# A change to a kernel

A Trainium2 kernel in Tile. Each change is traced through the code before it is run; then its result is given, and at the end why.

## The inputs

From the reference program:

~~~python
D_MODEL = 1024
BATCH = 1
SEQ = 256
DEPTH = 2
HEAD_DIM = 64
N_MIXERS = 4
GROUP_WIDTH = D_MODEL // N_MIXERS
N_HEADS = GROUP_WIDTH // HEAD_DIM
ROPE_THETA = 10000.0
EPS = 1e-6
Q_BLOCK = 128
NEG_INF = -1e30
NSA_CMP_LEN = 32
NSA_CMP_STRIDE = 16
NSA_SLC_LEN = 64
NSA_TOP_N = 16
NSA_WINDOW = 512
NSA_FORCED_LOCAL = 2
DIFF_HALF = HEAD_DIM // 2
MLSTM_CHUNK = 64
MLSTM_CONV = 4
DILATED_PATTERNS = ((128, 1), (512, 4), (2048, 16))
DILATED_PAD = 2048
D_FF = ((8 * D_MODEL + 3 * 256 - 1) // (3 * 256)) * 256
IN_SPLITS = (
    GROUP_WIDTH,
    HEAD_DIM, HEAD_DIM,
    HEAD_DIM, HEAD_DIM,
    HEAD_DIM, HEAD_DIM,
    3 * N_HEADS,
    GROUP_WIDTH, GROUP_WIDTH, GROUP_WIDTH,
    GROUP_WIDTH, GROUP_WIDTH,
    N_HEADS, N_HEADS, GROUP_WIDTH,
    GROUP_WIDTH, GROUP_WIDTH, GROUP_WIDTH,
)
D_IN = sum(IN_SPLITS)
kernel_name = 'hybrid_nsa_diff_mlstm_dilated_trunk'
_drawn_inputs = setup_inputs
def setup_inputs(seed: int = 0) -> dict:
    key = jax.random.key(seed)
    k = jax.random.split(key, 20)
    f32 = jnp.float32
    def normal(kk, shape, scale):
        return jax.random.normal(kk, shape, f32) * scale
    def gain(kk, shape):
        return 1.0 + 0.02 * jax.random.normal(kk, shape, f32)
    forget_bias = jnp.linspace(3.0, 6.0, N_HEADS, dtype=f32)
    mlstm_gate_b = jnp.stack([normal(k[10], (DEPTH, N_HEADS), 0.1),
                              forget_bias + normal(k[11], (DEPTH, N_HEADS), 0.1)], axis=1)
    return {
        'x': normal(k[0], (BATCH, SEQ, D_MODEL), 1.0),
        'norm_mix': gain(k[1], (DEPTH, D_MODEL)),
        'w_in': normal(k[2], (DEPTH, D_MODEL, D_IN), D_MODEL ** -0.5),
        'nsa_cmp_pos': normal(k[3], (DEPTH, 2, NSA_CMP_LEN, HEAD_DIM), 0.1),
        'nsa_cmp_w': normal(k[4], (DEPTH, 2, NSA_CMP_LEN * HEAD_DIM, HEAD_DIM), (NSA_CMP_LEN * HEAD_DIM) ** -0.5),
        'diff_lambda': normal(k[5], (DEPTH, 4, DIFF_HALF), 0.1),
        'diff_norm': gain(k[6], (DEPTH, HEAD_DIM)),
        'mlstm_conv_w': normal(k[7], (DEPTH, MLSTM_CONV, GROUP_WIDTH), MLSTM_CONV ** -0.5),
        'mlstm_conv_b': normal(k[8], (DEPTH, GROUP_WIDTH), 0.02),
        'mlstm_wq': normal(k[9], (DEPTH, N_HEADS, HEAD_DIM, HEAD_DIM), HEAD_DIM ** -0.5),
        'mlstm_wk': normal(k[12], (DEPTH, N_HEADS, HEAD_DIM, HEAD_DIM), HEAD_DIM ** -0.5),
        'mlstm_gate_b': mlstm_gate_b,
        'mlstm_norm': gain(k[13], (DEPTH, GROUP_WIDTH)),
        'w_out': normal(k[14], (DEPTH, D_MODEL, D_MODEL), D_MODEL ** -0.5),
        'norm_ffn': gain(k[15], (DEPTH, D_MODEL)),
        'w_gate': normal(k[16], (DEPTH, D_MODEL, D_FF), D_MODEL ** -0.5),
        'w_up': normal(k[17], (DEPTH, D_MODEL, D_FF), D_MODEL ** -0.5),
        'w_down': normal(k[18], (DEPTH, D_FF, D_MODEL), D_FF ** -0.5),
        'norm_final': gain(k[19], (D_MODEL,)),
    }
def setup_inputs(seed=0):
    import zlib
    import numpy as np
    out = dict(_drawn_inputs(seed))
    spreads = {}
    factors = {'diff_norm': 4.89,
     'mlstm_conv_b': 4.437,
     'mlstm_norm': 7.387,
     'norm_ffn': 2.781,
     'norm_final': 7.98,
     'nsa_cmp_pos': 3.115}
    for name, (base, spread) in spreads.items():
        noise = np.random.default_rng([zlib.crc32(name.encode()), seed]).standard_normal(out[name].shape)
        drawn = base * np.exp(spread * noise) if base else spread * noise
        out[name] = jnp.asarray(drawn.astype(out[name].dtype))
    for name, factor in factors.items():
        out[name] = (out[name] * factor).astype(out[name].dtype)
    return out
~~~

## The kernel

This version passes the check below. Parts that the changes do not touch are left out, as marked.

~~~python
import math
from contextlib import ExitStack
import numpy as np
import concourse.bass as bass
import concourse.tile as tile
from concourse import mybir
from concourse._compat import with_exitstack
F32 = mybir.dt.float32
F32R = mybir.dt.float32r
BF = mybir.dt.bfloat16
AF = mybir.ActivationFunctionType
OP = mybir.AluOpType
AX = mybir.AxisListType
PSUM = bass.MemoryType.PSUM
P = 128
SEQ = 256
D = 1024
NH = 4
HD = 64
KB = D // P
D_IN = 2964
D_FF = 2816
# ... lines 23 to 28 stand in the diff
            ag=(640, 12), bq=(652, 256), bk=(908, 256), bv=(1164, 256), cu=(1420, 256), cv=(1676, 256),
            ci=(1932, 4), cf=(1936, 4), co=(1940, 256), dq=(2196, 256), dk=(2452, 256), dv=(2708, 256))
_ORDER = ['aq', 'ks', 'kw', 'kc', 'vc', 'vs', 'vw', 'ag', 'ci', 'cf', 'cu', 'cv', 'co',
          'bq', 'bk', 'dq', 'dk', 'bv', 'dv']
COL = {}
_c = 0
for _n in _ORDER:
    COL[_n] = _c
    _c += _SRC[_n][1]
CHUNKS = [(c, min(512, D_IN - c)) for c in range(0, D_IN, 512)]
FSEG = [(0, 256)] + [(256 + 512 * i, 512) for i in range(5)]
GORD = [0, 2, 1, 3]
_KC = dict(cos64=128, sin64=128, cos32=64, sin32=64, mdiag=128, moff=128, cadd=30, c01=30, bdk=2, bd60=4, sel=64)
KOFF = {}
_c = 0
for _n, _w in _KC.items():
    KOFF[_n] = _c
    _c += _w
KCOLS = _c
_KB = dict(ident=128, causal=256, mdil=256, causalT=128)
BOFF = {}
_c = 0
for _n, _w in _KB.items():
    BOFF[_n] = _c
# ... lines 53 to 60 stand in the diff
    par = ctx.enter_context(tc.tile_pool(name="par", bufs=2))
    wp = ctx.enter_context(tc.tile_pool(name="wp", bufs=2))
    work = ctx.enter_context(tc.tile_pool(name="work", bufs=1))
    sm = ctx.enter_context(tc.tile_pool(name="sm", bufs=2))
    ps = ctx.enter_context(tc.tile_pool(name="ps", bufs=1, space=PSUM))
    def mmbank(name):
        return ps.tile([P, 512], F32, name=name, tag="mm", bufs=4)
    def aux(name):
        return ps.tile([P, 512], F32, name=name, tag="aux", bufs=3)
    def pvbank(name):
        return ps.tile([P, 512], F32, name=name, tag="pv", bufs=1)
    xs = const.tile([P, 2, D], F32, name="xs")
# ... lines 73 to 81 stand in the diff
        return kbt[:, BOFF[n]:BOFF[n] + _KB[n]]
    bigp = ctx.enter_context(tc.tile_pool(name="bigp", bufs=1))
    cur = {}
    slot = [0]
    def t4():
# ... lines 87 to 94 stand in the diff
        return work.tile([P, NH, HD], F32, name=name, tag="w256", bufs=4)
    def halves(name):
        return [work.tile([P, 2, SEQ], F32R, name=name + str(i), tag="aT", bufs=12) for i in range(2)]
    nhalf = const.tile([P, 8], F32, name="nhalf")
    V.memset(nhalf, -0.5)
    uT = const.tile([P, 2, 260], F32, name="uT")
    G.memset(uT[:, :, 0:3], 0.0)
    v1c = const.tile([P, 2, NH, HD + 1], F32, name="v1c")
    v1d = const.tile([P, 2, NH, HD + 1], F32, name="v1d")
    for v in (v1c, v1d):
        G.memset(v[:, :, :, HD:HD + 1], 1.0)
# ... lines 106 to 132 stand in the diff
        V.tensor_tensor(out=lp, in0=d['lamv'][:, 0:4:2, :], in1=d['lamv'][:, 1:4:2, :], op=OP.mult)
        V.tensor_reduce(out=ls, in_=lp, op=OP.add, axis=AX.X)
        le = par.tile([P, 2], F32, name="le")
        S.activation(le, ls, AF.Exp)
        d['nlam'] = par.tile([P, 1], F32, name="nlam")
        V.scalar_tensor_tensor(out=d['nlam'], in0=le[:, 1:2], scalar=-lam_init, in1=le[:, 0:1],
                               op0=OP.add, op1=OP.subtract)
        d['subg'] = par.tile([P, HD], F32, name="subg")
        V.tensor_scalar(d['subg'], d['dnorm'], 1.0 - lam_init, None, op0=OP.mult)
        d['hgh'] = par.tile([P, 256], F32, name="hgh")
        V.tensor_scalar(d['hgh'], d['mnorm'], 0.5, None, op0=OP.mult)
        return d
    def weight_unit(src):
        n = src.shape[-1]
# ... lines 147 to 155 stand in the diff
        T.matmul(acc, xh, wl, start=False, stop=False)
        T.matmul(acc, xl, wh, start=False, stop=last)
    def rstd_of(ms, shape, name):
        e = sm.tile([P] + shape, F32, name=name + "e")
        r = sm.tile([P] + shape, F32, name=name)
        n = 1
        for s in shape:
            n *= s
        G.tensor_scalar(e, ms, EPS, None, op0=OP.add)
        nh = nhalf[:, :n]
        if len(shape) == 2:
# ... lines 167 to 194 stand in the diff
        t2 = w512("rope2")[:, :n * w].rearrange("p (n w) -> p n w", n=n)
        eng.tensor_tensor(out=dst, in0=zsrc, in1=c[:, None, :].to_broadcast([P, n, w]), op=OP.mult)
        eng.tensor_tensor(out=t2[:, :, 0:hd], in0=zsrc[:, :, hd:w],
# ... lines 198 to 204 stand in the diff
        def zc(n, t, w):
            return z[:, t, COL[n]:COL[n] + w]
# ... lines 207 to 215 stand in the diff
        pv5 = pc.rearrange("p (m a q r) -> p m q a r", m=2, a=16, q=8, r=2)
        for half in range(2):
            q = slice(64 * half, 64 * half + 64)
            S.activation(ext[q, :, :, 0:16], pv5[q, :, :, :, half], AF.Copy)
        py = aux("yT")
        yv = py[:, 0:36].rearrange("p (m n) -> p m n", m=2)
        for m in range(2):
            cw = t4().rearrange("p (q n) -> p q n", q=8)
            G.dma_start(cw, cmpw[l, :, m])
            for p in range(8):
                T.matmul(yv[:, m, :], cw[:, p, :], ext[:, m, p, :], start=(p == 0), stop=(p == 7))
        ys = work.tile([P, 2, 18], F32, name="ys")
        S.activation(ys, yv, AF.Copy)
        rk = work.tile([P, NCMP], F32, name="rk")
        rv = work.tile([P, NH, NCMP], F32, name="rv")
        for half in range(2):
            q = slice(64 * half, 64 * half + 64)
            V.tensor_tensor(out=rk[q], in0=ys[q, 0, half:half + 15],
                            in1=ys[q, 0, 16 + half:17 + half].to_broadcast([64, NCMP]), op=OP.add)
# ... lines 235 to 240 left out
        V.tensor_tensor(out=kcb, in0=pk[:, None, 0:NCMP].to_broadcast([P, 2, NCMP]), in1=kc('bdk')[:, :, None].to_broadcast([P, 2, NCMP]), op=OP.mult)
        vcb = work.tile([60, NH, HD], F32, name="vcb")
        V.tensor_tensor(out=vcb, in0=heads(pk[0:60, 256:512], 4), in1=kc('bd60', 60)[:, :, None].to_broadcast([60, NH, HD]),
                        op=OP.mult)
# ... lines 245 to 249 left out
        S.activation(q0, heads(pq, 2), AF.Copy, scale=0.125)
# ... lines 251 to 257 left out
        V.tensor_scalar(gs, gs, 0.5, 0.5, op0=OP.mult, op1=OP.add)
        def m4(n):
            return kc(n).rearrange("p (t n) -> p t n", t=2)
        cs = work.tile([P, 2, NH, NCMP], F32, name="cs")
        nm = sm.tile([P, 2, NH], F32, name="cnm")
        pcv = pcs[:, 0:120].rearrange("p (t h n) -> p t h n", t=2, h=4)
        for t in range(2):
            V.tensor_tensor(out=cs[:, t], in0=pcv[:, t], in1=m4('cadd')[:, t, None, :].to_broadcast([P, NH, NCMP]),
                            op=OP.add)
        V.tensor_reduce(out=nm, in_=cs, op=OP.max, axis=AX.X)
        V.tensor_tensor(out=cs, in0=cs, in1=nm[:, :, :, None].to_broadcast([P, 2, NH, NCMP]), op=OP.subtract)
        S.activation(cs, cs, AF.Exp)
        for t in range(2):
            V.tensor_tensor(out=cs[:, t], in0=cs[:, t], in1=m4('c01')[:, t, None, :].to_broadcast([P, NH, NCMP]),
                            op=OP.mult)
        zz = sm.tile([P, 2, NH], F32, name="czz")
        V.tensor_reduce(out=zz, in_=cs, op=OP.add, axis=AX.X)
        V.tensor_scalar(zz, zz, 1e-30, None, op0=OP.max)
        V.reciprocal(out=zz, in_=zz)
        V.tensor_tensor(out=zz, in0=zz, in1=gs[:, :, 0:4], op=OP.mult)
        V.tensor_tensor(out=cs, in0=cs, in1=zz[:, :, :, None].to_broadcast([P, 2, NH, NCMP]), op=OP.mult)
        pct = aux("csT")
        for t in range(2):
            T.transpose(pct[0:60, t * P:(t + 1) * P], cs[:, t].rearrange("p h n -> p (h n)"), ident)
        cT = work.tile([60, SEQ], F32, name="cT")
        S.activation(cT, pct[0:60, 0:SEQ], AF.Copy)
        pco = aux("ocmp")
# ... lines 285 to 311 stand in the diff
                    if t == 1 or b == 0:
# ... lines 313 to 320 stand in the diff
                    for m in range(2):
                        S.activation(pm[:, b, m, 0:ns * P].rearrange("p (s k) -> p s k", s=ns), s4[:, m], AF.Exp,
                                     bias=nma[:, h, m:m + 1], accum_out=zs[:, h, m:m + 1])
                pT = t4().rearrange("p (b m s k) -> p b m s k", b=2, m=2, s=2)
                for s in range(ns):
                    pt = aux("pTa")
                    for b in range(2):
                        for m in range(2):
                            i = 2 * b + m
                            T.transpose(pt[:, i * P:(i + 1) * P], pm[:, b, m, s * P:(s + 1) * P], ident)
                    p5 = pt.rearrange("p (b m k) -> p b m k", b=2, m=2)
                    if s == 0:
                        S.activation(pT[:, :, :, s, :], p5, AF.Copy)
                    else:
                        V.tensor_copy(pT[:, :, :, s, :], p5)
                for b in range(2):
                    h = 2 * b + r
                    for m, vn in enumerate(('vs', 'vw')):
                        for s in range(ns):
# ... lines 340 to 349 left out
    def mixer_c(l, z, d, o):
        ci = COL['ci']
        gt = sm.tile([P, 2, 8], F32, name="gt")
        V.tensor_tensor(out=gt, in0=z[:, :, ci:ci + 8], in1=d['gateb'][:, None, :].to_broadcast([P, 2, 8]), op=OP.add)
        fa = sm.tile([P, 2, NH], F32, name="fa")
        S.activation(fa, gt[:, :, 4:8], AF.Abs)
        S.activation(fa, fa, AF.Exp, scale=-1.0)
        w = sm.tile([P, 2, NH], F32, name="lw")
        V.tensor_scalar(w, fa, 2.0, None, op0=OP.add)
        V.reciprocal(out=w, in_=w)
        V.tensor_tensor(out=w, in0=w, in1=fa, op=OP.mult)
        w2 = sm.tile([P, 2, NH], F32, name="lw2")
        V.tensor_tensor(out=w2, in0=w, in1=w, op=OP.mult)
        pl = sm.tile([P, 2, NH], F32, name="lpl")
        V.tensor_scalar(pl, w2, 1.0 / 15.0, None, op0=OP.mult)
        for c in (13.0, 11.0, 9.0, 7.0, 5.0, 3.0):
            V.scalar_tensor_tensor(out=pl, in0=pl, scalar=1.0 / c, in1=w2, op0=OP.add, op1=OP.mult)
        V.scalar_tensor_tensor(out=pl, in0=pl, scalar=1.0, in1=w, op0=OP.add, op1=OP.mult)
        lf = sm.tile([P, 2, NH], F32, name="lf")
        V.tensor_scalar(lf, gt[:, :, 4:8], 0.0, None, op0=OP.min)
        V.scalar_tensor_tensor(out=lf, in0=pl, scalar=-2.0, in1=lf, op0=OP.mult, op1=OP.add)
        pg = aux("gT")
        for t in range(2):
            T.transpose(pg[0:4, t * P:(t + 1) * P], lf[:, t, :], ident)
            T.transpose(pg[0:4, 256 + t * P:256 + (t + 1) * P], gt[:, t, 0:4], ident)
        rF, rG, rM = (w256("rows").rearrange("p a b -> p (a b)")[0:4] for _ in range(3))
        V.tensor_tensor_scan(out=rF, data0=ones4, data1=pg[0:4, 0:256], initial=0.0, op0=OP.mult, op1=OP.add)
# ... lines 377 to 383 stand in the diff
        for a in (nmh, nml):
            V.tensor_copy(a[:, 256:384], a[:, 128:256].bitcast(F32))
        pb = aux("gB")
        for t in range(2):
            T.transpose(pb[:, t * 8:t * 8 + 4], rG[:, t * P:(t + 1) * P], ident[0:4, 0:4])
            T.transpose(pb[:, t * 8 + 4:t * 8 + 8], rF[:, t * P:(t + 1) * P], ident[0:4, 0:4])
        gm = sm.tile([P, 2, 8], F32, name="gm")
        V.tensor_copy(gm, pb[:, 0:16].rearrange("p (t n) -> p t n", t=2))
        emt = sm.tile([P, 2, NH], F32, name="emt")
        S.activation(emt, gm[:, :, 4:8], AF.Exp, scale=-1.0)
        cu = COL['cu']
        pu = aux("uTp")
        for t in range(2):
            for b in range(2):
                T.transpose(pu[:, b * SEQ + t * P:b * SEQ + (t + 1) * P], z[:, t, cu + b * P:cu + (b + 1) * P], ident)
        S.activation(uT[:, :, 3:259], heads(pu, 2), AF.Copy)
        uc = q512("uc")
        cw = d['conv']
        for b in range(2):
            V.tensor_scalar(uc[:, b], uT[:, b, 3:259], cw[:, b, 3:4], cw[:, b, 4:5], op0=OP.mult, op1=OP.add)
            for j in (2, 1, 0):
                V.scalar_tensor_tensor(out=uc[:, b], in0=uT[:, b, j:j + 256], scalar=cw[:, b, j:j + 1], in1=uc[:, b],
                                       op0=OP.mult, op1=OP.add)
        th = q512("th")
        S.activation(th, uc, AF.Tanh, scale=0.5)
        V.scalar_tensor_tensor(out=uc, in0=th, scalar=1.0, in1=uc, op0=OP.add, op1=OP.mult)
        qk = []
        for i, sc in enumerate((1.0, 0.25 * 0.125)):
            pq = aux("qkc")
            for b in range(2):
                T.matmul(pq[:, b * SEQ:(b + 1) * SEQ], d['wqk'][:, i, b, :], uc[:, b], start=True, stop=True)
            a = q512("qkc")
            S.activation(a, heads(pq, 2), AF.Copy, scale=sc)
            qk.append(a)
        qT, kT = qk
        em = []
        for r in range(2):
            q = slice(64 * r, 64 * r + 64)
            er = heads(t4()[:, 0:768], 2)
            em.append(er)
# ... lines 424 to 431 stand in the diff
                S.activation(er[:, b, 256:384], pe[:, 256:384], AF.Exp, bias=gm[:, 1, h:h + 1])
            for st in range(2):
                n = 256 if st == 0 else 128
                pS = aux("sC")
                for b in range(2):
                    T.matmul(pS[:, b * n:(b + 1) * n], kT[q, b, st * P:(st + 1) * P], qT[q, b, 256 - n:256],
                             start=True, stop=True)
                e = er[:, :, (0 if st == 0 else 256):(256 if st == 0 else 384)]
                V.tensor_tensor(out=e, in0=heads(pS[:, 0:2 * n], 2), in1=e, op=OP.mult)
        cv = COL['cv']
        for t in range(2):
            G.tensor_copy(v1c[:, t, :, 0:HD], heads(z[:, t, cv:cv + 256], 4))
        og = q512("og")
        S.activation(og, z[:, :, COL['co']:COL['co'] + 256], AF.Tanh, scale=0.5)
        V.scalar_tensor_tensor(out=og, in0=og, scalar=1.0, in1=d['hgh'][:, None, :].to_broadcast([P, 2, 256]),
                               op0=OP.add, op1=OP.mult)
        for t in range(2):
            po = pvbank("oc")
            for h in range(NH):
                dst = po[:, h * 65:(h + 1) * 65]
# ... lines 452 to 457 left out
            p4 = heads(po[:, 0:260], 4)
# ... lines 459 to 464 left out
            sq = w256("hsq")
            S.activation(sq, hh, AF.Square, scale=0.125)
            ms = sm.tile([P, NH], F32, name="hms")
# ... lines 468 to 472 left out
    def qk_T(z, col, n, hd, scale, tag, eng):
# ... lines 474 to 481 left out
        qT = q512("qT" + tag)
        kT = q512("kT" + tag)
        S.activation(qT, heads(pq, 2), AF.Copy, scale=scale)
        V.tensor_copy(kT.rearrange("p b t -> p (b t)"), pk)
        return qT, kT
    def mixer_b(l, z, d, o):
        qT, kT = qk_T(z, COL['bq'], 16, 16, 32.0 ** -0.5, "b", G)
        for t in range(2):
            n = P * (t + 1)
            am = heads(t4(), 4)
            for i in range(2):
# ... lines 493 to 495 left out
                for c in range(2):
# ... lines 497 to 499 left out
                    sc = heads(bank[:, 0:2 * n], 2)
# ... lines 501 to 504 left out
                    for b in range(2):
                        S.activation(pmb[:, c, b, 0:n], sc[:, b], AF.Exp, bias=nmb[:, c, b:b + 1],
                                     accum_out=zb[:, c, b:b + 1])
# ... lines 508 to 514 left out
            for s in range(t + 1):
                pt = aux("aT")
# ... lines 517 to 524 left out
            p4 = heads(po[:, 0:256], 4)
            sq = w256("bsq")
# ... lines 527 to 529 left out
            ms = sm.tile([P, NH], F32, name="bms")
# ... lines 531 to 534 left out
    def mixer_d(l, z, d, o):
        qT, kT = qk_T(z, COL['dq'], 8, 32, 0.125, "d", G)
        for t in range(2):
            G.tensor_copy(v1d[:, t, :, 0:HD], heads(z[:, t, COL['dv']:COL['dv'] + 256], 4))
        for t in range(2):
# ... lines 540 to 542 left out
            for r in range(2):
                q = slice(64 * r, 64 * r + 64)
                bank = aux("sd")
                sc = heads(bank[:, 0:2 * n], 2)
                for b in range(2):
                    T.matmul(sc[:, b], qT[q, b, t * P:(t + 1) * P], kT[q, b, 0:n], start=True, stop=False)
                    T.matmul(sc[:, b], kbc('ident'), kbc('causal')[:, 0:P] if t == 0 else kbc('mdil'), start=False,
                             stop=True)
                V.tensor_reduce(out=nmd[:, r], in_=sc, op=OP.max, axis=AX.X, negate=True)
                for b in range(2):
                    S.activation(pm[:, 2 * b + r, 0:n], sc[:, b], AF.Exp, bias=nmd[:, r, b:b + 1])
            dT = t4().rearrange("p (s h k) -> p s h k", s=2, h=NH)
            for s in range(t + 1):
                pt = aux("dT")
                for h in range(NH):
                    T.transpose(pt[:, h * P:(h + 1) * P], pm[:, h, s * P:(s + 1) * P], ident)
                mul = kc('mdiag' if s == t else 'moff')
                V.tensor_tensor(out=dT[:, s], in0=heads(pt, 4), in1=mul[:, None, :].to_broadcast([P, NH, P]), op=OP.mult)
            po = pvbank("od")
            for h in range(NH):
                for s in range(t + 1):
                    T.matmul(po[:, h * 65:(h + 1) * 65], dT[:, s, h, :], v1d[:, s, h, :], start=(s == 0), stop=(s == t))
            p4 = heads(po[:, 0:260], 4)
            rz = sm.tile([P, NH], F32, name="rzd")
# ... lines 567 to 584 stand in the diff
        def finish(i, o):
            pt = aux("oT")
            for t in range(2):
                for b in range(2):
                    T.transpose(pt[:, b * SEQ + t * P:b * SEQ + (t + 1) * P], o[:, t, b * P:(b + 1) * P], ident)
            hi, lo = oT[i] = halves("oT")
            S.activation(hi, heads(pt, 2), AF.Copy)
            V.tensor_tensor(out=lo, in0=heads(pt, 2), in1=hi.bitcast(F32), op=OP.subtract)
        def group(i, f):
# ... lines 594 to 610 stand in the diff
                group(1, mixer_c)
        group(2, mixer_b)
# ... lines 613 to 635 stand in the diff
            G.tensor_scalar(rh[t], rs[t], 0.5, None, op0=OP.mult)
            G.tensor_tensor(out=r2[t], in0=rh[t], in1=rs[t], op=OP.mult)
        gT = bigp.tile([P, NFB * 2 * SEQ], F32R, name="gT", tag="big").rearrange("p (k a t) -> p k a t", a=2, k=NFB)
        off = 0
        blk = 0
        for si, (f0, fw) in enumerate(FSEG):
# ... lines 642 to 655 stand in the diff
                ua = acc[1][t] if nb == 2 else acc[0][t][:, 256:512]
                th = w512("fth")[:, 0:fw]
                S.activation(th, ga, AF.Tanh, scale=rh[t])
                V.scalar_tensor_tensor(out=th, in0=th, scalar=1.0, in1=ga, op0=OP.add, op1=OP.mult)
                V.scalar_tensor_tensor(out=th, in0=th, scalar=r2[t], in1=ua, op0=OP.mult, op1=OP.mult)
                pt = aux("gTp")
                for j in range(nk):
                    T.transpose(pt[:, j * P:(j + 1) * P], th[:, j * P:(j + 1) * P], ident)
                pv = pt[:, 0:fw].rearrange("p (j t) -> p j t", j=nk)
                hi, lo = (gT[:, blk:blk + nk, i, t * P:(t + 1) * P] for i in range(2))
# ... lines 666 to 681 stand in the diff
    def put(n, a):
        a = np.asarray(a, np.float32)
        kf[:a.shape[0], KOFF[n]:KOFF[n] + _KC[n]] = a.reshape(a.shape[0], -1)
    for dim, tag in ((64, '64'), (32, '32')):
        inv = (np.float32(1.0) / (np.float32(10000.0) ** (np.arange(0, dim, 2, dtype=np.float32) / np.float32(dim)))).astype(np.float32)
        ang = (np.arange(SEQ, dtype=np.float32)[:, None] * inv[None, :]).astype(np.float32)
        c, s = np.cos(ang), np.sin(ang)
        put('cos' + tag, np.concatenate([c, c], 1).reshape(2, P, dim).transpose(1, 0, 2))
        put('sin' + tag, np.concatenate([-s, s], 1).reshape(2, P, dim).transpose(1, 0, 2))
    i = np.arange(P)
# ... lines 692 to 696 left out
    t = np.arange(SEQ)
    ok = (np.arange(NCMP)[None, :] * 16 + 31 <= t[:, None])
    put('c01', ok.reshape(2, P, NCMP).transpose(1, 0, 2))
    put('cadd', np.where(ok, 0.0, NEG).reshape(2, P, NCMP).transpose(1, 0, 2))
# ... lines 701 to 705 left out
    put('sel', np.tile(np.eye(64), (2, 1)))
    kb = np.zeros((P, BCOLS), np.float32)
    kb[:, BOFF['ident']:BOFF['ident'] + P] = np.eye(P)
    tm = np.where(df.T >= 0, 0.0, NEG)
    kb[:, BOFF['causal']:BOFF['causal'] + 256] = np.tile(tm, (1, 2))
    kb[:, BOFF['causalT']:BOFF['causalT'] + P] = tm.T
    off = np.where(mult(df.T + P) > 0, 0.0, NEG)
    kb[:, BOFF['mdil']:BOFF['mdil'] + 256] = np.concatenate([off, tm], 1)
    return np.eye(P, dtype=np.float32), kf, kb.astype(ml_dtypes.bfloat16)
def _layout(inp):
    c = np.ascontiguousarray
    f = {k: np.asarray(v) for k, v in inp.items()}
    a = {}
    a['x'] = c(f['x'].reshape(SEQ, D))
    def blocks(w, segs):
        L, r, _ = w.shape
        w4 = w.reshape(L, r // P, P, -1).transpose(0, 2, 1, 3)
        return c(np.concatenate([w4[..., s].reshape(L, P, -1) for s in segs], axis=-1))
    order = np.concatenate([np.arange(_SRC[n][0], _SRC[n][0] + _SRC[n][1]) for n in _ORDER])
    a['w_in'] = blocks(f['w_in'][:, :, order], [slice(c0, c0 + w) for c0, w in CHUNKS])
    wo = f['w_out'].reshape(DEPTH, 4, 256, D)[:, GORD].reshape(DEPTH, D, D)
    a['w_out'] = blocks(wo, [slice(None)])
    gu = np.concatenate([f['w_gate'], f['w_up']], axis=-1)
    segs = []
    for f0, fw in FSEG:
        gi, ui = np.arange(f0, f0 + fw), np.arange(D_FF + f0, D_FF + f0 + fw)
# ... lines 732 to 759 stand in the diff
    nc = bacc.Bacc("TRN2", target_bir_lowering=False, num_devices=1)
    a = _layout(inputs)
    arrays, args = {}, []
    for n in _ARGS:
        arrays[f"in_{n}_dram"] = a[n]
        args.append(nc.dram_tensor(f"in_{n}_dram", a[n].shape, mybir.dt.from_np(a[n].dtype), kind="ExternalInput").ap())
    args.append(nc.dram_tensor("out_0_dram", (SEQ, D), F32, kind="ExternalOutput").ap())
    with tile.TileContext(nc) as tc:
        trunk(tc, *args)
    r = run_bass_kernel_spmd(nc, [arrays], core_ids=[0])
    return r.results[0]["out_0_dram"].reshape(1, SEQ, D)
~~~

## The check

Each version is built for the chip and then run in the instruction-level simulator with its race detector on. The run must end, and the outputs must be finite and agree with the reference within bounds. A version can fail by a data race, a semaphore race, a deadlock, NaN or inf, wrong values, a read of memory that it has not written, or a refusal by the build. The simulator fills memory that was never written with NaN and refuses most reads of bytes that still belong to an earlier tile. Tile gives a tile its slot at its first write; tiles of one tag take their slots in the order in which the code first writes them, while other ready work may be reordered; a deadlock over slots is found when the kernel is built.

## Change 1, to the kernel above

~~~diff
--- before.py
+++ after.py
@@ -23,6 +23,7 @@
 NFB = D_FF // P
 DEPTH = 2
 EPS = 1e-6
+SPLIT_PRIO = 400
 NCMP = 15
 NEG = -1e30
 _SRC = dict(aq=(0, 256), kc=(256, 64), vc=(320, 64), ks=(384, 64), vs=(448, 64), kw=(512, 64), vw=(576, 64),
@@ -53,8 +54,7 @@
     _c += _w
 BCOLS = _c
 @with_exitstack
-def trunk(ctx, tc, x, w_in, w_out, w_gu, w_dn, gains, gfin, cmpw, cmppos, lamv, dnorm, convp, wqk, gateb, mnorm,
-          ident_d, kf, kb, out):
+def trunk(ctx, tc, x, w_in, w_out, w_gu, w_dn, gains, gfin, cmpw, chan, rowp, ident_d, kf, kb, out):
     nc = tc.nc
     V, S, G, T = nc.vector, nc.scalar, nc.gpsimd, nc.tensor
     const = ctx.enter_context(tc.tile_pool(name="const", bufs=1))
@@ -73,9 +73,12 @@
     ident = const.tile([P, P], F32, name="ident")
     kft = const.tile([P, KCOLS], F32, name="kft")
     kbt = const.tile([P, BCOLS], BF, name="kbt")
-    S.dma_start(ident, ident_d)
-    for t in range(2):
-        S.dma_start(xs[:, t, :], x[t * P:(t + 1) * P, :])
+    gain = const.tile([P, DEPTH, 2, KB], F32, name="gain")
+    nc.sync.dma_start(ident, ident_d)
+    for h in range(2):
+        nc.sync.dma_start(xs[:, 0, h * 512:(h + 1) * 512], x[0:P, h * 512:(h + 1) * 512])
+    S.dma_start(gain, gains)
+    S.dma_start(xs[:, 1], x[P:2 * P])
     def kc(n, rows=P):
         return kft[0:rows, KOFF[n]:KOFF[n] + _KC[n]]
     def kbc(n):
@@ -87,8 +90,8 @@
         i = 2 * D_IN + slot[0] % 6 * 1024
         slot[0] += 1
         return cur['big'][:, i:i + 1024]
-    def q512(name):
-        return work.tile([P, 2, SEQ], F32, name=name, tag="q512", bufs=6)
+    def q512(name, dt=F32):
+        return work.tile([P, 2, SEQ], dt, name=name, tag="q512", bufs=6)
     def w512(name):
         return work.tile([P, 512], F32, name=name, tag="w512", bufs=4)
     def w256(name):
@@ -106,27 +109,19 @@
     def bcast(ap):
         return ap.partition_broadcast(P)
     pars = []
-    def gain_tile(src):
-        g = par.tile([P, D], F32, name="gain", bufs=1)
-        G.dma_start(g, bcast(src))
-        return g
     def load_params(l):
         d = {}
-        d['gmix'] = gain_tile(gains[l, 0])
-        d['posr'] = par.tile([P, 2, 8, 2], F32, name="posr")
-        G.dma_start(d['posr'], cmppos[l])
-        d['gateb'] = par.tile([P, 8], F32, name="gateb")
-        G.dma_start(d['gateb'], bcast(gateb[l]))
-        d['conv'] = par.tile([P, 2, 5], F32, name="conv")
-        G.dma_start(d['conv'], convp[l])
-        d['wqk'] = par.tile([P, 2, 2, P], F32, name="wqk", bufs=1)
-        G.dma_start(d['wqk'], wqk[l])
-        d['mnorm'] = par.tile([P, 256], F32, name="mnorm")
-        G.dma_start(d['mnorm'], bcast(mnorm[l]))
-        d['lamv'] = par.tile([P, 4, 32], F32, name="lamv")
-        G.dma_start(d['lamv'], bcast(lamv[l]))
-        d['dnorm'] = par.tile([P, HD], F32, name="dnorm")
-        G.dma_start(d['dnorm'], bcast(dnorm[l]))
+        ch = par.tile([P, 554], F32, name="chan")
+        nc.sync.dma_start(ch, chan[l])
+        d['posr'] = ch[:, 0:32].rearrange("p (m q c) -> p m q c", m=2, q=8)
+        d['conv'] = ch[:, 32:42].rearrange("p (b j) -> p b j", b=2)
+        d['wqk'] = ch[:, 42:554].rearrange("p (i b n) -> p i b n", i=2, b=2)
+        rw = par.tile([P, 456], F32, name="rowp")
+        nc.sync.dma_start(rw, bcast(rowp[l]))
+        d['gateb'] = rw[:, 0:8]
+        d['mnorm'] = rw[:, 8:264]
+        d['lamv'] = rw[:, 264:392].rearrange("p (a b) -> p a b", a=4)
+        d['dnorm'] = rw[:, 392:456]
         lam_init = 0.8 - 0.6 * math.exp(-0.3 * l)
         lp = par.tile([P, 2, 32], F32, name="lp")
         ls = par.tile([P, 2], F32, name="ls")
@@ -147,9 +142,10 @@
         raw = wp.tile([P, 1024], F32, name="wraw", bufs=4)
         hi = wp.tile([P, 1024], F32R, name="whi", bufs=4)
         lo = wp.tile([P, 1024], F32R, name="wlo", bufs=4)
-        nc.sync.dma_start(raw[:, :n], src)
-        S.activation(hi[:, :n], raw[:, :n], AF.Copy)
-        V.tensor_tensor(out=lo[:, :n], in0=raw[:, :n], in1=hi[:, :n].bitcast(F32), op=OP.subtract)
+        with tc.high_priority(offset=SPLIT_PRIO):
+            nc.sync.dma_start(raw[:, :n], src)
+            S.activation(hi[:, :n], raw[:, :n], AF.Copy)
+            V.tensor_tensor(out=lo[:, :n], in0=raw[:, :n], in1=hi[:, :n].bitcast(F32), op=OP.subtract)
         return hi, lo
     def product(acc, xh, xl, wh, wl, first, last):
         T.matmul(acc, xh, wh, start=first, stop=False)
@@ -167,28 +163,26 @@
             nh = nh.rearrange("p (a b) -> p a b", a=shape[0])
         G.tensor_tensor(out=r, in0=e, in1=nh, op=OP.pow)
         return r
-    def norm_in(gain, tag):
+    def norm_in(gn, tag):
         pairs = [halves("hT") for _ in range(4)]
         rs = []
         for t in range(2):
             for h in range(2):
-                xg = w512("xg")
-                V.tensor_tensor(out=xg, in0=xs[:, t, h * 512:(h + 1) * 512], in1=gain[:, h * 512:(h + 1) * 512],
-                                op=OP.mult)
                 pt = aux("xT")
                 for j in range(4):
-                    T.transpose(pt[:, j * P:(j + 1) * P], xg[:, j * P:(j + 1) * P], ident)
-                p4 = pt.rearrange("p (j t) -> p j t", j=4)
-                for i in range(2):
-                    hi, lo = (a[:, :, t * P:(t + 1) * P] for a in pairs[2 * h + i])
-                    S.activation(hi, p4[:, 2 * i:2 * i + 2], AF.Copy)
-                    V.tensor_tensor(out=lo, in0=p4[:, 2 * i:2 * i + 2], in1=hi.bitcast(F32), op=OP.subtract)
+                    k = 4 * h + j
+                    pj = pt[:, j * P:(j + 1) * P]
+                    T.transpose(pj, xs[:, t, k * P:(k + 1) * P], ident)
+                    hi, lo = (a[:, k % 2, t * P:(t + 1) * P] for a in pairs[k // 2])
+                    S.activation(hi, pj, AF.Copy, scale=gn[:, k:k + 1])
+                    V.scalar_tensor_tensor(out=lo, in0=pj, scalar=gn[:, k:k + 1], in1=hi.bitcast(F32), op0=OP.mult,
+                                           op1=OP.subtract)
             sq = work.tile([P, D], BF, name="sq", bufs=1)
             ms = sm.tile([P, 1], F32, name="ms" + tag)
             S.activation(sq, xs[:, t, :], AF.Square, scale=1.0 / 32.0, accum_out=ms)
             rs.append(rstd_of(ms, [1], f"rstd{tag}{t}"))
         return pairs, rs
-    def rope(eng, zsrc, n, hd, t, dst):
+    def rope(eng, zsrc, n, hd, t, dst, twice=()):
         c = kc('cos64' if hd == 32 else 'cos32').rearrange("p (t d) -> p t d", t=2)[:, t, :]
         s = kc('sin64' if hd == 32 else 'sin32').rearrange("p (t d) -> p t d", t=2)[:, t, :]
         w = 2 * hd
@@ -198,7 +192,13 @@
                           in1=s[:, None, 0:hd].to_broadcast([P, n, hd]), op=OP.mult)
         eng.tensor_tensor(out=t2[:, :, hd:w], in0=zsrc[:, :, 0:hd],
                           in1=s[:, None, hd:w].to_broadcast([P, n, hd]), op=OP.mult)
-        eng.tensor_tensor(out=dst, in0=dst, in1=t2, op=OP.add)
+        if not twice:
+            eng.tensor_tensor(out=dst, in0=dst, in1=t2, op=OP.add)
+        for a, b, out in twice:
+            bc = [P, b - a, 2, w]
+            eng.tensor_tensor(out=out.rearrange("p (n c w) -> p n c w", c=2, w=w),
+                              in0=dst[:, a:b, None, :].to_broadcast(bc), in1=t2[:, a:b, None, :].to_broadcast(bc),
+                              op=OP.add)
     def heads(ap, n):
         return ap.rearrange("p (n w) -> p n w", n=n)
     def mixer_a(l, z, d, o):
@@ -207,9 +207,8 @@
         pc = aux("cT")
         for m, n in enumerate(('kc', 'vc')):
             for t in range(2):
-                src = zc(n, t, 64)[:, None, :].to_broadcast([P, 2, 64])
                 dup = w256("dup").rearrange("p a b -> p (a b)")[:, 0:P]
-                G.tensor_copy(heads(dup, 2), src)
+                G.tensor_copy(heads(dup, 2), zc(n, t, 64)[:, None, :].to_broadcast([P, 2, 64]))
                 T.transpose(pc[:, m * 256 + t * P:m * 256 + (t + 1) * P], dup, ident)
         ext = work.tile([P, 2, 8, 18], F32, name="ext")
         G.tensor_copy(ext[:, :, :, 16:18], d['posr'])
@@ -285,27 +284,35 @@
         for t in range(2):
             T.matmul(pco[:, t * 256:(t + 1) * 256], cT[:, t * P:(t + 1) * P], vcb.rearrange("p h d -> p (h d)"), start=True, stop=True)
         S.activation(o, heads(pco, 2), AF.Copy)
-        pr = aux("qTr")
+        pr = [aux("qTr") for _ in range(2)]
         pkk = aux("kTr")
         for t in range(2):
             ra = w512("ra")[:, 0:384]
-            rope(G, heads(z[:, t, COL['aq']:COL['aq'] + 384], 6), 6, 32, t, heads(ra, 6))
-            rd = w256("rd").rearrange("p (a b) d -> p a b d", a=2)
-            G.tensor_copy(rd, heads(ra[:, 256:384], 2)[:, :, None, :].to_broadcast([P, 2, 2, 64]))
-            for b in range(2):
-                T.transpose(pr[:, b * SEQ + t * P:b * SEQ + (t + 1) * P], ra[:, b * P:(b + 1) * P], ident)
-                T.transpose(pkk[:, (2 * t + b) * P:(2 * t + b + 1) * P], rd[:, b].rearrange("p a b -> p (a b)"), ident)
-        qT = q512("qTa")
-        kT = q512("kTa").rearrange("p s (m k) -> p s m k", m=2)
-        S.activation(qT, heads(pr, 2), AF.Copy, scale=0.125)
-        V.tensor_copy(kT.rearrange("p s m k -> p (s m k)"), pkk)
+            qd = w512("qd")
+            kd = w256("kd").rearrange("p a b -> p (a b)")
+            rope(G, heads(z[:, t, COL['aq']:COL['aq'] + 384], 6), 6, 32, t, heads(ra, 6), ((0, 4, qd), (4, 6, kd)))
+            for h in range(NH):
+                T.transpose(pr[h // 2][:, (h % 2) * SEQ + t * P:(h % 2) * SEQ + (t + 1) * P], qd[:, h * P:(h + 1) * P],
+                            ident)
+            for m in range(2):
+                T.transpose(pkk[:, (2 * t + m) * P:(2 * t + m + 1) * P], kd[:, m * P:(m + 1) * P], ident)
+        qs = [q512("qTa", F32R) for _ in range(2)]
+        kh = q512("kTa", F32R).rearrange("p s (m k) -> p s m k", m=2)
+        kl = q512("kTa", F32R)[0:64].rearrange("p s (m k) -> p s m k", m=2)
+        for i in range(2):
+            p3 = heads(pr[i], 2)
+            S.activation(qs[i], p3, AF.Copy, scale=0.125)
+            V.scalar_tensor_tensor(out=qs[i][64:P], in0=p3[64:P], scalar=0.125, in1=qs[i][64:P].bitcast(F32),
+                                   op0=OP.mult, op1=OP.subtract)
+        k4 = pkk.rearrange("p (s m k) -> p s m k", s=2, m=2)
+        S.activation(kh, k4, AF.Copy)
+        V.tensor_tensor(out=kl, in0=k4[0:64], in1=kh[0:64].bitcast(F32), op=OP.subtract)
         for t in range(2):
             ns = t + 1
             zs = sm.tile([P, NH, 2], F32, name="zsa")
             nma = sm.tile([P, NH, 2], F32, name="nma")
             po = pvbank("oa")
             for r in range(2):
-                q = slice(64 * r, 64 * r + 64)
                 pm = t4().rearrange("p (b m k) -> p b m k", b=2, m=2)
                 for b in range(2):
                     h = 2 * b + r
@@ -313,8 +320,9 @@
                         bank = aux("sa")
                     off = 0 if t else b * 256
                     sc = bank[:, off:off + 256 * ns]
-                    T.matmul(sc, qT[q, b, t * P:(t + 1) * P], kT[q, 0:ns].rearrange("p s m k -> p (s m k)"),
-                             start=True, stop=False)
+                    qh = qs[h // 2][:, h % 2, t * P:(t + 1) * P]
+                    T.matmul(sc, qh, kh[:, 0:ns].rearrange("p s m k -> p (s m k)"), start=True, stop=False)
+                    T.matmul(sc, qh[0:64], kl[:, 0:ns].rearrange("p s m k -> p (s m k)"), start=False, stop=False)
                     T.matmul(sc[:, 256 * t:], kbc('ident'), kbc('causal'), start=False, stop=True)
                     s4 = sc.rearrange("p (s m k) -> p m s k", s=ns, m=2)
                     V.tensor_reduce(out=nma[:, h], in_=s4, op=OP.max, axis=AX.XY, negate=True)
@@ -377,7 +385,7 @@
         V.tensor_tensor(out=rG, in0=pg[0:4, 256:512], in1=rF, op=OP.subtract)
         V.tensor_tensor_scan(out=rM, data0=ones4, data1=rG, initial=0.0, op0=OP.mult, op1=OP.max)
         V.tensor_tensor(out=rF, in0=rF, in1=rM, op=OP.add)
-        nmh, nml = (work.tile([4, 384], F32R, name="nm", bufs=2) for _ in range(2))
+        nmh, nml = negm[0:4], negm[32:36]
         V.tensor_scalar(nmh[:, 0:256], rM, -1.0, None, op0=OP.mult)
         V.scalar_tensor_tensor(out=nml[:, 0:256], in0=rM, scalar=-1.0, in1=nmh[:, 0:256].bitcast(F32),
                                op0=OP.mult, op1=OP.subtract)
@@ -424,8 +432,7 @@
             for b in range(2):
                 h = 2 * b + r
                 pe = aux("eC")
-                T.matmul(pe[:, 0:384], selrow[:, h], nmh, start=True, stop=False)
-                T.matmul(pe[:, 0:384], selrow[:, h], nml, start=False, stop=False)
+                T.matmul(pe[:, 0:384], selrow[:, h], negm, start=True, stop=False)
                 for off in (0, 256):
                     T.matmul(pe[:, off:off + P], kbc('ident'), kbc('causalT'), start=False, stop=off > 0)
                 S.activation(er[:, b, 0:256], pe[:, 0:256], AF.Exp, bias=gm[:, 0, h:h + 1])
@@ -567,18 +574,21 @@
             V.reciprocal(out=rz, in_=p4[:, :, HD])
             V.tensor_tensor(out=heads(o[:, t], 4), in0=p4[:, :, 0:HD],
                             in1=rz[:, :, None].to_broadcast([P, NH, HD]), op=OP.mult)
-    S.dma_start(kft, kf)
-    S.dma_start(kbt, kb)
-    selrow = const.tile([4, NH, P], F32R, name="selrow")
-    V.tensor_copy(selrow, ident[0:4, 0:4, None].to_broadcast([4, NH, P]))
+    selrow = const.tile([36, NH, P], F32R, name="selrow")
+    negm = const.tile([36, 384], F32R, name="negm")
     ones4 = const.tile([4, SEQ], F32, name="ones4")
-    V.memset(ones4, 1.0)
     sel = const.tile([P, 256], F32, name="sel")
-    V.tensor_copy(heads(sel, 4), kc('sel')[:, None, :].to_broadcast([P, NH, HD]))
-    d = load_params(0)
+    def load_consts():
+        nc.sync.dma_start(kft, kf)
+        nc.sync.dma_start(kbt, kb)
+        for a in (selrow.rearrange("p h n -> p (h n)"), negm):
+            V.tensor_scalar(a, ident[0:36, 0:1].to_broadcast([36, a.shape[1]]), 0.0, None, op0=OP.mult)
+        for r in (0, 32):
+            V.tensor_copy(selrow[r:r + 4], ident[r:r + 4, r:r + 4, None].to_broadcast([4, NH, P]))
+        V.memset(ones4, 1.0)
+        V.tensor_copy(heads(sel, 4), kc('sel')[:, None, :].to_broadcast([P, NH, HD]))
     for l in range(DEPTH):
-        hT, rs = norm_in(d['gmix'], "m")
-        gffn = gain_tile(gains[l, 1])
+        hT, rs = norm_in(gain[:, l, 0], "m")
         cur['big'] = bigp.tile([P, 2 * D_IN + 6 * 1024], F32, name="zbig", tag="big")
         z = cur['big'][:, 0:2 * D_IN].rearrange("p (t c) -> p t c", t=2)
         oT = [None] * 4
@@ -594,17 +604,27 @@
             o = work.tile([P, 2, 256], F32, name="o", bufs=2)
             f(l, z, d, o)
             finish(i, o)
+        def columns(src, nu, w, accs, pairs, first):
+            units = []
+            for u in range(nu):
+                units.append(weight_unit(src[:, u * 2 * w:(u + 1) * 2 * w]))
+            steps = [(u, t) for u in range(nu) for t in range(2)]
+            if first:
+                steps.sort(key=lambda v: v[1])
+            for u, t in steps:
+                wh, wl = units[u]
+                for k in range(2):
+                    xh, xl = (a[:, k, t * P:(t + 1) * P] for a in pairs[u])
+                    cs = slice(k * w, (k + 1) * w)
+                    product(accs[t], xh, xl, wh[:, cs], wl[:, cs], u == 0 and k == 0, u == nu - 1 and k == 1)
         for c, (c0, w) in enumerate(CHUNKS):
-            acc = [mmbank(f"zp{t}") for t in range(2)]
-            for u in range(4):
-                wh, wl = weight_unit(w_in[l, :, 8 * c0 + u * 2 * w:8 * c0 + (u + 1) * 2 * w])
-                for t in range(2):
-                    for k in range(2):
-                        xh, xl = (a[:, k, t * P:(t + 1) * P] for a in hT[u])
-                        cs = slice(k * w, (k + 1) * w)
-                        product(acc[t][:, 0:w], xh, xl, wh[:, cs], wl[:, cs], u == 0 and k == 0, u == 3 and k == 1)
+            acc = [mmbank(f"zp{t}")[:, 0:w] for t in range(2)]
+            columns(w_in[l, :, 8 * c0:8 * (c0 + w)], 4, w, acc, hT, c == 0)
+            if l == 0 and c == 0:
+                load_consts()
+                d = load_params(0)
             for t in range(2):
-                S.activation(z[:, t, c0:c0 + w], acc[t][:, 0:w], AF.Copy, scale=rs[t])
+                S.activation(z[:, t, c0:c0 + w], acc[t], AF.Copy, scale=rs[t])
             if c == 1:
                 group(0, mixer_a)
             if c == 2:
@@ -613,23 +633,27 @@
         group(3, mixer_d)
         def wide(src, opair, nblk, name):
             acc = [[mmbank(f"{name}{t}{h}") for h in range(2)] for t in range(2)]
-            for kk in range(nblk):
-                wh, wl = weight_unit(src[:, kk * D:(kk + 1) * D])
+            def step(kk, t, h, w):
+                xh, xl = (a[:, t * P:(t + 1) * P] for a in opair(kk))
+                cs = slice(h * 512, (h + 1) * 512)
+                product(acc[t][h], xh, xl, w[0][:, cs], w[1][:, cs], kk == 0, kk == nblk - 1)
+            tail = nblk - 4
+            for kk in range(tail):
+                w = weight_unit(src[:, kk * D:(kk + 1) * D])
                 for t in range(2):
-                    xh, xl = (a[:, t * P:(t + 1) * P] for a in opair(kk))
                     for h in range(2):
-                        cs = slice(h * 512, (h + 1) * 512)
-                        product(acc[t][h], xh, xl, wh[:, cs], wl[:, cs], kk == 0, kk == nblk - 1)
+                        step(kk, t, h, w)
+            ws = [weight_unit(src[:, kk * D:(kk + 1) * D]) for kk in range(tail, nblk)]
             for t in range(2):
                 for h in range(2):
+                    for kk in range(tail, nblk):
+                        step(kk, t, h, ws[kk - tail])
                     xx = xs[:, t, h * 512:(h + 1) * 512]
                     V.tensor_tensor(out=xx, in0=acc[t][h], in1=xx, op=OP.add)
         wide(w_out[l], lambda kk: [a[:, kk % 2] for a in oT[kk // 2]], KB, "op")
-        hT, rs = norm_in(gffn, "f")
+        hT, rs = norm_in(gain[:, l, 1], "f")
         if l + 1 < DEPTH:
             d = load_params(l + 1)
-        else:
-            gf = gain_tile(gfin[0])
         rh = [sm.tile([P, 1], F32, name=f"rh{t}") for t in range(2)]
         r2 = [sm.tile([P, 1], F32, name=f"r2{t}") for t in range(2)]
         for t in range(2):
@@ -642,14 +666,8 @@
             nb = 2 if fw == 512 else 1
             acc = [[mmbank(f"f{i}{t}") for t in range(2)] for i in range(nb)]
             for i in range(nb):
-                for u in range(4):
-                    wh, wl = weight_unit(w_gu[l, :, off:off + 1024])
-                    off += 1024
-                    for t in range(2):
-                        for k in range(2):
-                            xh, xl = (a[:, k, t * P:(t + 1) * P] for a in hT[u])
-                            cs = slice(k * 512, (k + 1) * 512)
-                            product(acc[i][t], xh, xl, wh[:, cs], wl[:, cs], u == 0 and k == 0, u == 3 and k == 1)
+                columns(w_gu[l, :, off:off + 4096], 4, 512, acc[i], hT, si == 0)
+                off += 4096
             nk = fw // P
             for t in range(2):
                 ga = acc[0][t][:, 0:fw]
@@ -666,16 +684,26 @@
                 S.activation(hi, pv, AF.Copy)
                 V.tensor_tensor(out=lo, in0=pv, in1=hi.bitcast(F32), op=OP.subtract)
             blk += nk
+        if l + 1 == DEPTH:
+            gf = par.tile([P, D], F32, name="gfin", bufs=1)
+            nc.sync.dma_start(gf, bcast(gfin[0]))
         wide(w_dn[l], lambda kk: [gT[:, kk, i] for i in range(2)], NFB, "dn")
     yy = bigp.tile([P, 2, D], F32, name="yy", tag="big")
     for t in range(2):
-        sq = work.tile([P, D], BF, name="sq", bufs=1)
-        ms = sm.tile([P, 1], F32, name="msfin")
-        S.activation(sq, xs[:, t, :], AF.Square, scale=1.0 / 32.0, accum_out=ms)
-        r = rstd_of(ms, [1], f"rfin{t}")
-        y = yy[:, t]
-        V.scalar_tensor_tensor(out=y, in0=xs[:, t, :], scalar=r, in1=gf, op0=OP.mult, op1=OP.mult)
-        nc.sync.dma_start(out[t * P:(t + 1) * P, :], y)
+        ms = sm.tile([P, 2], F32, name="msfin")
+        for h in range(2):
+            hs = slice(h * 512, (h + 1) * 512)
+            sq = work.tile([P, D], BF, name="sq", bufs=1)[:, hs]
+            S.activation(sq, xs[:, t, hs], AF.Square, scale=1.0 / 32.0, accum_out=ms[:, h:h + 1])
+            (G if h == 0 else V).tensor_tensor(out=yy[:, t, hs], in0=xs[:, t, hs], in1=gf[:, hs], op=OP.mult)
+        e = sm.tile([P, 1], F32, name="efin")
+        V.scalar_tensor_tensor(out=e, in0=ms[:, 0:1], scalar=EPS, in1=ms[:, 1:2], op0=OP.add, op1=OP.add)
+        r = sm.tile([P, 1], F32, name="rfin")
+        G.tensor_tensor(out=r, in0=e, in1=nhalf[:, 0:1], op=OP.pow)
+        S.activation(yy[:, t, 0:512], yy[:, t, 0:512], AF.Copy, scale=r)
+        V.tensor_scalar(yy[:, t, 512:D], yy[:, t, 512:D], r, None, op0=OP.mult)
+        for h, q in ((0, S), (1, nc.sync)):
+            q.dma_start(out[t * P:(t + 1) * P, h * 512:(h + 1) * 512], yy[:, t, h * 512:(h + 1) * 512])
 def _consts():
     import ml_dtypes
     kf = np.zeros((P, KCOLS), np.float32)
@@ -732,28 +760,26 @@
         segs += [np.concatenate([gi, ui])] if fw == 256 else [gi, ui]
     a['w_gu'] = blocks(gu, segs)
     a['w_dn'] = blocks(f['w_down'], [slice(None)])
-    a['gains'] = c(np.stack([f['norm_mix'], f['norm_ffn']], axis=1))
+    g = np.stack([f['norm_mix'], f['norm_ffn']], axis=1)
+    a['gains'] = c(g.reshape(DEPTH, 2, KB, P).transpose(3, 0, 1, 2))
     a['gfin'] = c(f['norm_final'].reshape(1, D))
     w = f['nsa_cmp_w'].reshape(DEPTH, 2, 2, 8, 2, HD, HD)
     a['cmpw'] = c(w.transpose(0, 4, 5, 1, 3, 2, 6).reshape(DEPTH, P, 2, 8, P))
     w = f['nsa_cmp_pos'].reshape(DEPTH, 2, 2, 8, 2, HD)
-    a['cmppos'] = c(w.transpose(0, 4, 5, 1, 3, 2).reshape(DEPTH, P, 2, 8, 2))
-    a['lamv'] = c(f['diff_lambda'])
-    a['dnorm'] = c(f['diff_norm'])
+    pos = w.transpose(0, 4, 5, 1, 3, 2).reshape(DEPTH, P, 32)
     cw = np.concatenate([f['mlstm_conv_w'], f['mlstm_conv_b'][:, None]], axis=1)
-    a['convp'] = c(cw.reshape(DEPTH, 5, 2, P).transpose(0, 3, 2, 1))
+    conv = cw.reshape(DEPTH, 5, 2, P).transpose(0, 3, 2, 1).reshape(DEPTH, P, 10)
     wqk = np.zeros((DEPTH, P, 2, 2, P), f['mlstm_wq'].dtype)
     for i, n in enumerate(('mlstm_wq', 'mlstm_wk')):
         for h in range(NH):
             r = 64 * (h % 2)
             wqk[:, r:r + 64, i, h // 2, r:r + 64] = f[n][:, h]
-    a['wqk'] = wqk
-    a['gateb'] = c(f['mlstm_gate_b'].reshape(DEPTH, 8))
-    a['mnorm'] = c(f['mlstm_norm'])
+    a['chan'] = c(np.concatenate([pos, conv, wqk.reshape(DEPTH, P, 512)], axis=-1))
+    a['rowp'] = c(np.concatenate([f['mlstm_gate_b'].reshape(DEPTH, 8), f['mlstm_norm'],
+                                  f['diff_lambda'].reshape(DEPTH, 128), f['diff_norm']], axis=-1))
     a['ident'], a['kf'], a['kb'] = _consts()
     return a
-_ARGS = ['x', 'w_in', 'w_out', 'w_gu', 'w_dn', 'gains', 'gfin', 'cmpw', 'cmppos', 'lamv', 'dnorm', 'convp', 'wqk',
-         'gateb', 'mnorm', 'ident', 'kf', 'kb']
+_ARGS = ['x', 'w_in', 'w_out', 'w_gu', 'w_dn', 'gains', 'gfin', 'cmpw', 'chan', 'rowp', 'ident', 'kf', 'kb']
 def kernel(**inputs):
     import concourse.bacc as bacc
     from concourse.bass_utils import run_bass_kernel_spmd
~~~

### Trace

1. The diff, hunk by hunk.
   - `SPLIT_PRIO = 400` is added; the `trunk` signature takes `chan` and `rowp`.
   - `gain` [128,2,2,8] joins `const`; the first DMAs move queues.
   - `q512` gains a dtype.
   - `load_params` uses two packed tiles, 554 and 456 columns.
   - `weight_unit` runs at high priority.
   - `norm_in` transposes raw `xs` and applies the gain from PSUM.
   - `rope` gains `twice`.
   - `mixer_a` splits q and k into hi/lo F32R; tags `aux`, `w512`, `w256`, `q512`.
   - `mixer_c` uses one 36-row `negm` with `selrow`.
   - Constants load inside chunk 0.
   - `columns` and the `wide` tail hold four weight units.
   - The final norm is split in halves.
   - Host packing follows.

2. Host packing against the device views. `pos` is 32 columns, ordered m, q, pair as before; `conv` is 2·5 = 10; `wqk` is 2·2·128 = 512. The sum is 554, cut at 32 and 42. `rowp` is 8+256+128+64 = 456, cut at 8, 264, 392. `_ARGS` has 14 names; `trunk` takes those 14, in that order, then `out`. The `gains` transpose (3,0,1,2) yields P, layer, kind, block, the shape of `gain`. All agree.

3. `norm_in`: is the gain on the right axis after the transpose? Block k = 4h+j puts channel 128k+p on partition p, and `gn[:, k:k+1]` holds that channel. Destination `pairs[k // 2]`, row `k % 2`: k=0 goes to pair 0 row 0, k=5 to pair 2 row 1, k=7 to pair 3 row 1, as the removed 2h+i indexing did. `hi` is the rounded p·g and `lo` is p·g − hi. VectorE has one PSUM input. TensorE writes block j+1 of the bank while ScalarE and VectorE read block j. Is that a bank collision? The Trainium skill's PSUM page says any two engines on one bank and quadrant collide, even for reads; the tile framework orders same-bank accesses within a tensor, so these are serialized.

4. Names and first reads. `ident` and `xs` are loaded before `norm_in`, `gain` too. `kft` is first read by `load_consts` after its DMA, then by mixers from c=1. `d` is assigned at l=0, c=0, and `group(0, mixer_a)` reads it at c=1. For l=1, `load_params(1)` follows the FFN norm; `chan` and `rowp` have two buffers. `gf` is filled before the final read. The closures find `selrow` and `negm` assigned before any call.

5. `rope` with `twice`. n=6, w=64: `dst` and `t2` are 384 wide. Entry (0,4,qd) writes 4·2·64 = 512, all of `qd`; (4,6,kd) writes 256, all of `kd`. Input strides are 64, 0, 1: three free dimensions plus partition, within the four step/count pairs. Everything is in SBUF, legal for GpSimd. `w512` has four slots. First writes go ra0, t2_0, qd0, ra1, then t2_1 waits for ra0, which frees after the two sums of t=0. The later qd1 waits for t2_0, free likewise. No cycle there.

6. `aux` has three slots, and `pr[0]`, `pr[1]`, `pkk` are live together. Could a fourth be needed first? The preceding `pco` is drained by `S.activation(o, ...)`; the next, `sa`, comes after the copies out of the three. Their evacuation takes no `aux` slot, so the rotation advances.

7. q and k arithmetic. Head h occupies `qd` columns 128h..128h+127 twice, so the transpose gives q_h on partitions 0–63 and again on 64–127, in bank h//2, half h%2. `qs` starts as rounded 0.125·q; rows 64–127 become 0.125·q − hi, elementwise in place. `kd` similarly doubles k, so `kh` has khi in both halves. The K=128 matmul gives (qhi+qlo)·khi. The K=64 matmul adds qhi·klo. The missing qlo·klo is tiny. `kl` rows 64–127 are never written; does anything read them? `kl` is itself sliced `[0:64]`, so no. Heads h=2b+r select `qs[b]` half r. Only the first matmul starts the group; the causal one stops it. The q and k tiles take four of `q512`'s six slots.

8. `negm`. Both `selrow` (36×512) and `negm` (36×384) are fully zeroed from `ident`, so rows 4–31 are finite. Rows 0–3 and 32–35 of `selrow` receive identities from `ident[r:r+4, r:r+4]`. `nml` is written at partition 32 from inputs starting at 0: both SBUF inputs share quadrant 0, and the output starts on a quadrant. Columns 256–383 are copied for both. K=36 sums nmh[h] and nml[h], equal to the two removed matmuls. The layer-1 rewrite waits for layer-0 readers through tile dependencies.

9. `columns`. w=512 gives units of 1024; last chunk 2964−2560 = 404 gives 808 of 3232 columns. Four units fill the four slots of `wraw`, `whi`, `wlo` before any matmul needs a fifth. With `first`, steps run t=0 u=0..3, then t=1; start flags fall on u=0,k=0 of each bank and stop on u=3,k=1. FFN sources advance 4096 as four 1024 steps did.

10. `wide`. w_out: nblk 8, tail 4, blocks 0–3 then 4–7 held. w_dn: nblk 22, tail 18, held 18–21. Each of four banks sees start at kk=0 and stop at nblk−1. The held units exactly fill four slots, while earlier ones release after their steps. Could priority create a loop: a later split on ScalarE ahead of the z evacuation? A split takes a slot only after the old unit's matmuls are scheduled, and those need the evacuation that frees their `mm` bank; that evacuation is therefore already ahead in the order. The Trainium skill does not say how `high_priority` works.

11. Space. Removed parameters total 10128 bytes; packed pairs take about 8080–8130 and `gfin` 4096. `gain` adds 128, `negm` 1536, while `nm` frees 3072. Growth is under 1 KiB. The visible sum is near 198 KB plus small tiles, against about 213 KB, so no close limit shows.

12. Final norm. Each half accumulates x²/1024; `e` is ms0+EPS+ms1, the full mean plus EPS. Then y = x·gf·r: the product x·gf by GpSimd on half 0 and VectorE on half 1, the scaling by r by ScalarE on half 0 and VectorE on half 1. Each half is then stored. `yy` reuses tag `big` after the last `gT` read; both halves are written before being scaled.

13. No fault has been found. The riskiest new access is the 36-row `negm` matmul over rows 4–31, closed by the `V.tensor_scalar(a, ident[0:36, 0:1]...)` zero fill. Next is the four-unit hold, closed by `bufs=4`. The remaining doubt is scheduling under raised priority. The forecast is a pass.

Verdict before the run: it passes the check (chance of passing: 86 in 100).

### Result

The version passed the check.

## Why change 1 passed

A near version produced NaN or inf:

~~~text
NonfiniteError: xT_138 has 16384 nan elements, 100%
~~~

From that version to this one:

~~~diff
--- before.py
+++ after.py
@@ -79,4 +79,5 @@
         nc.sync.dma_start(xs[:, 0, h * 512:(h + 1) * 512], x[0:P, h * 512:(h + 1) * 512])
     S.dma_start(gain, gains)
+    S.dma_start(xs[:, 1], x[P:2 * P])
     def kc(n, rows=P):
         return kft[0:rows, KOFF[n]:KOFF[n] + _KC[n]]
@@ -608,6 +609,4 @@
             for u in range(nu):
                 units.append(weight_unit(src[:, u * 2 * w:(u + 1) * 2 * w]))
-                if l == 0 and first and u == 0 and pairs is hT0:
-                    nc.sync.dma_start(xs[:, 1], x[P:2 * P])
             steps = [(u, t) for u in range(nu) for t in range(2)]
             if first:
@@ -619,5 +618,4 @@
                     cs = slice(k * w, (k + 1) * w)
                     product(accs[t], xh, xl, wh[:, cs], wl[:, cs], u == 0 and k == 0, u == nu - 1 and k == 1)
-        hT0 = hT
         for c, (c0, w) in enumerate(CHUNKS):
             acc = [mmbank(f"zp{t}")[:, 0:w] for t in range(2)]
~~~

The easiest place to break is the moved load of the second half of `x`. `norm_in(gain[:, l, 0], "m")` is traced at the top of the layer loop, and its t=1 trip runs `T.transpose(pj, xs[:, t, k * P:(k + 1) * P], ident)`. `S.dma_start(xs[:, 1], x[P:2 * P])` stands far above that call, so the transposes depend on the load.

The near version issued that DMA inside `columns`, after the first `weight_unit`, when `norm_in` had already been traced. Dependencies follow the order of the code, so the read had no writer to wait for, and the later DMA could at most wait for the reader. Memory never written holds NaN, and `xT_138 has 16384 nan elements, 100%` names the `aux("xT")` tile. 16384 is 128·128, one transposed block, likely the first of t=1. The rule comes from the code order, the check's NaN fill and the message.

The other late loads hold: `load_consts()` and `load_params(0)` run at c=0, before the first mixer at c=1, and layer 0's `norm_in` reads only `xs`, `gain`, `ident` and `nhalf`.

The trace in hindsight. The forecast was right. Step 4 decided it: "`ident` and `xs` are loaded before `norm_in`" is true, but it quotes no DMA line and does not treat the two halves of `xs` apart. Step 13 ranks the `negm` matmul as riskiest; the near run broke at the `xs[:, 1]` load. Step 2 is false in "`_ARGS` has 14 names; `trunk` takes those 14": both have 13, and `out` is the fourteenth tensor argument. Step 11's sums recount to 10128 removed and 8080 packed, with visible growth of 640 bytes. Step 10 rests on a guess about how priority orders splits; the pass settles that the build finds no deadlock and enough space. The `negm` rows and slot waits also pass in the simulator; the chip is not run.

To carry over. When a change moves or splits input loads to start them later, find for each slice the first instruction in code order that reads it, and check that the DMA writing that slice is traced before it.
